# A change to a kernel

A Trainium2 kernel in Tile. Each change is traced through the code before it is run; then its result is given, and at the end why.

## The inputs

From the reference program:

~~~python
D_MODEL = 1024
BATCH = 1
SEQ = 512
DEPTH = 2
MLA_HEADS = 8
MLA_NOPE = 64
MLA_ROPE = 32
MLA_V = 64
MLA_Q_RANK = 256
MLA_KV_RANK = 128
ROPE_BASE = 10000.0
Q_BLOCK = 128
POS_MAX_OFFSET = 4096
MLSTM_HEADS = 4
MLSTM_DH = 64
MLSTM_CHUNK = 64
M_INIT = -1e30
SSD_HEADS = 4
SSD_HEADDIM = 64
SSD_GROUPS = 2
SSD_HPG = SSD_HEADS // SSD_GROUPS
SSD_STATE = 128
SSD_CONV = 5
SSD_CHUNK = 128
MLA_OUT = MLA_HEADS * MLA_V
MLSTM_W = MLSTM_HEADS * MLSTM_DH
SSD_INNER = SSD_HEADS * SSD_HEADDIM
MIX_WIDTH = MLA_OUT + MLSTM_W + SSD_INNER
SSD_CONV_DIM = SSD_INNER + 2 * SSD_GROUPS * SSD_STATE
IN_SIZES = (MLA_Q_RANK, MLA_KV_RANK, MLA_ROPE,
            MLSTM_W, MLSTM_W, MLSTM_W, MLSTM_W, 4 * MLSTM_HEADS,
            SSD_INNER, SSD_CONV_DIM, 2 * SSD_HEADS)
IN_WIDTH = sum(IN_SIZES)
N_GROUPS = 4
EXPERTS_PER_GROUP = 4
N_EXPERTS = N_GROUPS * EXPERTS_PER_GROUP
TOP_K = 2
D_EXPERT = 256
DEEPNORM_ALPHA = (2 * DEPTH) ** 0.25
DEEPNORM_BETA = (8 * DEPTH) ** -0.25
def setup_inputs(seed=0):
    out = dict(first_inputs(seed))
    for name, value in second_inputs(seed + 1).items():
        if name != "x":
            out[name + "_2"] = value
    return out
def setup_inputs(seed=0):
    import zlib
    import numpy as np
    out = dict(_drawn_inputs(seed))
    spreads = {}
    factors = {'mla_q_norm': 8.0,
     'mla_kv_norm': 8.0,
     'mlstm_norm': 8.0,
     'ssd_conv_b': 5.749,
     'ssd_d': 8.0,
     'ssd_norm': 6.686,
     'router_group_b': 7.279,
     'router_expert_b': 8.0,
     'norm_mix_w_2': 3.586,
     'gdn_norm_w_2': 17.921,
     'lru_conv_b_2': 8.977,
     'lru_gate_a_b_2': 198.424,
     'lru_gate_x_b_2': 53.082,
     'norm_mlp_w_2': 11.393,
     'final_norm_w_2': 22.054}
    for name, (base, spread) in spreads.items():
        noise = np.random.default_rng([zlib.crc32(name.encode()), seed]).standard_normal(out[name].shape)
        drawn = base * np.exp(spread * noise) if base else spread * noise
        out[name] = __import__('jax').numpy.asarray(drawn.astype(out[name].dtype))
    for name, factor in factors.items():
        out[name] = (out[name] * factor).astype(out[name].dtype)
    return out
~~~

## The kernel

This version passes the check below. Parts that the changes do not touch are left out, as marked.

~~~python
import math
from contextlib import ExitStack, contextmanager
import concourse.bass as bass
import concourse.tile as tile
from concourse import mybir
F32 = mybir.dt.float32
FR = mybir.dt.float32r
BF = mybir.dt.bfloat16
I32 = mybir.dt.int32
AF = mybir.ActivationFunctionType
OP = mybir.AluOpType
AX = mybir.AxisListType
P = 128
S = 512
NT = S // P
D = 1024
KD = D // P
NEG = -1e30
TCKW = dict(schedule_with_timeline_sim=True)
from itertools import chain as chain_
# ... lines 21 to 35 left out
    def rearrange(self, *a, **k):
        return HL(self.h.rearrange(*a, **k), self.l.rearrange(*a, **k))
# ... lines 38 to 47 left out
class Kernel:
    def __init__(self, tc, a, out, dbg=None, stage=None):
# ... lines 50 to 55 left out
        self.gate = []
# ... lines 57 to 65 left out
    def t(pool, tag, shape, dt=F32, bufs=None):
        kw = {} if bufs is None else {"bufs": bufs}
        return pool.tile(list(shape), dt, name=tag, tag=tag, **kw)
    def hl(self, pool, tag, shape, bufs=None):
        return HL(self.t(pool, tag + "h", shape, FR, bufs), self.t(pool, tag + "l", shape, FR, bufs))
    def ps(self, kind, shape, dt=F32):
        pool = self.banks[kind]
        n = 1
        for s in shape[1:]:
            n *= s
        full = pool.tile([P, 512], dt, name=kind, tag=kind)
        v = full[:shape[0], :n]
        if len(shape) == 3:
            v = v.rearrange("p (a b) -> p a b", b=shape[2])
        elif len(shape) == 4:
            v = v.rearrange("p (a b c) -> p a b c", b=shape[2], c=shape[3])
        return v
    PSUM = {"mix": dict(tr=1, dc=2, sm=3), "att": dict(tr=1, sc=2, pt=2, po=1),
            "moe": dict(tr=2, pg=1, py=1, ht=1, sm=1), "hyb": dict(tr=1, dc=1, sm=4), "mlp": dict(tr=2, dn=3)}
    def psum_for(self, phase):
        self.psx.close()
        for kind, n in self.PSUM[phase].items():
# ... lines 88 to 96 left out
    def split(self, dst, src, heng="act", leng="dve"):
        nc = self.nc
        if heng == "act":
            nc.scalar.copy(dst.h, src)
        elif heng == "pool":
            nc.gpsimd.tensor_scalar(dst.h, src, 1.0, None, op0=OP.mult)
        else:
            nc.vector.tensor_copy(dst.h, src)
        (nc.gpsimd if leng == "pool" else nc.vector).tensor_tensor(dst.l, src, dst.h, op=OP.subtract)
    def split_cols(self, perm, dst, src, heng, leng):
        if perm is None:
            return self.split(dst, src, heng, leng)
        d, s = (x.rearrange("p (g c) -> p g c", c=c) for x, c in ((dst, perm[0]), (src, perm[1])))
        for to, at, n in perm[2]:
# ... lines 111 to 127 stand in the diff
        h = self.t(pool, tag + "_h", [P, n], F32)
        y = self.t(pool, tag + "_y", [P, n], F32)
        v.tensor_scalar(h, x, 0.5 * scale, 0.5 * eps, op0=OP.mult, op1=OP.add)
        v.tensor_scalar(y.bitcast(I32), h.bitcast(I32), -0.5, 1597463007.0 - 2.0 ** 22 - 2.0 ** 31, op0=OP.mult, op1=OP.add)
        for it in range(3):
            to = out if it == 2 else y
            if n == 1:
# ... lines 135 to 151 left out
    def pump(self):
        while self.tasks:
# ... lines 154 to 161 left out
            self.loaded.append(t)
    def load(self, t, rings):
# ... lines 164 to 166 left out
        rings = list(rings)
        for r in rings:
            r.live += 1
        with self.tc.high_priority(self.ahead):
            for k0 in range(0, t.kt, 2 * per):
# ... lines 172 to 175 left out
                g = self.gate.pop(0) if self.gate else None
# ... lines 177 to 181 left out
                for src, at in t.segs:
                    n = src.shape[1]
                    s = src if t.kp else src[k0 * P:(k0 + m) * P]
                    s = s.rearrange("(p k) n -> p k n", p=P) if t.kp else s.rearrange("(k p) n -> p k n", p=P)
                    self.nc.sync.dma_start(rv[:, :, at:at + n], s)
# ... lines 187 to 208 left out
    def _consts(self, tmp):
# ... lines 210 to 213 left out
        self.ident = mk("ident", OP.is_equal)
# ... lines 215 to 222 left out
    def rope_tables(self):
# ... lines 224 to 226 left out
        with ExitStack() as x:
            w = self.pool(x, "rope", side="right")
            pi = self.t(w, "pi", [NT, P], I32)
            nc.sync.dma_start(pi, self.a["positions"].rearrange("b (t p) -> (b t) p", p=P))
            pf4 = self.t(w, "pf4", [NT, P])
            nc.vector.tensor_copy(pf4, pi)
            pp = self.ps("tr", [P, NT])
            nc.tensor.transpose(pp, pf4, self.ident[:NT, :NT])
# ... lines 235 to 237 left out
            for i, f in enumerate(INV_FREQ):
# ... lines 239 to 244 left out
            import numpy as np
            c1 = float(np.float32(6.28125))
            r = 2 * math.pi - c1
            c2 = float(np.float32(np.round(r * 2 ** 20) / 2 ** 20))
            c3 = float(np.float32(r - c2))
# ... lines 250 to 272 left out
            pt = self.ps("tr", [P, NT, P])
            for i in range(NT):
                nc.tensor.transpose(pt[:, i, :], tk[:, i, :], self.ident)
            self.ropeT = self.t(c, "ropeT", [P, S])
            nc.scalar.copy(self.ropeT, pt.rearrange("p t q -> p (t q)"))
    def to_T(self, dst, src, i, gc=None, bc=None, pool=None, rs=None):
        nc = self.nc
        for g in range(KD // 4):
            p = self.ps("tr", [P, 4, P])
            for j in range(4):
                f = 4 * g + j
                if rs is None:
                    nc.tensor.transpose(p[:, j, :], src[:, f * P:(f + 1) * P], self.ident)
                else:
                    nc.tensor.matmul(p[:, j, :], src[:, f * P:(f + 1) * P], rs, start=True, stop=True)
            d = dst[:, 4 * g:4 * g + 4, i * P:(i + 1) * P]
            if gc is None:
# ... lines 290 to 292 left out
            for j in range(4):
                f = 4 * g + j
                if bc is None:
                    nc.scalar.activation(d.h[:, j], p[:, j], AF.Copy, scale=gc[:, f:f + 1])
                    nc.vector.scalar_tensor_tensor(d.l[:, j], p[:, j], gc[:, f:f + 1], d.h[:, j], op0=OP.mult,
                                                   op1=OP.subtract)
                elif f in (3, 6, 7):
                    nc.scalar.activation(y[:, j], p[:, j], AF.Identity, scale=gc[:, f:f + 1], bias=bc[:, f:f + 1])
                else:
                    nc.vector.tensor_scalar(y[:, j], p[:, j], gc[:, f:f + 1], bc[:, f:f + 1], op0=OP.mult, op1=OP.add)
# ... lines 303 to 307 left out
    def tok_steps(self, xT, key, ncols, evac, kd=KD, ks=None, step=KD):
        w = self.take(key)
        ks = ks or list(range(kd))
# ... lines 311 to 335 left out
    def log1pexp(self, pool, tag, x, shape):
        nc, v = self.nc, self.nc.vector
        T = lambda s: self.t(pool, tag + s, shape)
        ab, z, z2, acc = T("a"), T("z"), T("s"), T("c")
        v.scalar_tensor_tensor(ab, x, -1.0, x, op0=OP.mult, op1=OP.max)
        nc.scalar.activation(ab, ab, AF.Exp, scale=-1.0)
# ... lines 342 to 351 left out
    def decay(self, pool, tag, mask, negrow, col, bufs=2):
        nc = self.nc
        p = self.ps("dc", [P, 4, P])
        for h in range(4):
            nc.tensor.transpose(p[:, h, :], negrow[:, h:h + 1].to_broadcast([P, P]), self.ident)
        w = self.t(pool, tag, [P, 4, P], bufs=bufs)
        nc.vector.tensor_tensor(w, mask[:, None, :].to_broadcast([P, 4, P]), p, op=OP.subtract)
        for h in range(4):
            nc.scalar.activation(w[:, h, :], w[:, h, :], AF.Exp, bias=col[:, h:h + 1])
        return w
    def moments(self, pool, r, sums, jk, eps, eng=None):
        nc, v = self.nc, self.nc.vector
        T = lambda tag: self.t(pool, tag, [P, 1], bufs=2)
        nm, ss, rs = T("lnnm"), T("lnss"), T("lnrs")
        if sums.shape[1] > 1:
            sm = T("lnsm")
# ... lines 368 to 370 left out
        nc.scalar.activation(jk, r, AF.Square, bias=nm, accum_out=ss)
# ... lines 372 to 378 left out
    def mixer_layer(self, l):
# ... lines 380 to 392 left out
        pr = self.par
        al, dtb = pr["al"], pr["dtb"]
        gbv = pr["gb"].rearrange("p (d k h) -> p d k h", d=2, k=2)
# ... lines 396 to 434 left out
        with ExitStack() as y:
            at = self.pool(y, f"att{l}")
# ... lines 437 to 460 left out
    def ssd_conv(self, l, m, XT):
        nc, a = self.nc, self.a
        cw = self.par["cw"]
# ... lines 464 to 482 left out
                pt = self.ps("tr", [P, 4, P])
# ... lines 484 to 488 left out
    def ssd_scan(self, l, m, mm_, Z):
# ... lines 490 to 492 left out
        dsk, gn = self.par["dsk"], self.par["sgn"]
# ... lines 494 to 567 left out
            pt = self.ps("tr", [P, 4, P])
# ... lines 569 to 571 left out
    def mlstm_gates(self, m, IG, Bc, Bt):
        nc, v = self.nc, self.nc.vector
        U = self.t(m, "U", [P, 2, 16])
# ... lines 575 to 581 left out
        dg = self.t(m, "dg", [32, 32])
# ... lines 583 to 623 left out
                pt = self.ps("tr", [P, 4, P])
# ... lines 625 to 632 left out
    def mlstm(self, l, m, XT):
# ... lines 634 to 658 left out
        for c in range(NT):
            if c == AT:
                self.proj_tok(XT, (l, "o"), 256, lambda i, p: nc.scalar.activation(To[:, i, :], p, AF.Tanh, scale=0.5))
# ... lines 662 to 714 left out
    def mla_in(self, l, m, tmp, XT):
        nc, a, v = self.nc, self.a, self.nc.vector
        gcol = self.par["gcol"]
# ... lines 718 to 725 left out
        pq = self.ps("tr", [P, 2, NT])
        ms = self.t(m, "ms", [P, 2, NT])
        for n, fs in enumerate(((0, 1), (2,))):
# ... lines 729 to 736 left out
        for n, fs in enumerate(((0, 1), (2,))):
            pr = self.ps("tr", [P, NT, P])
            for i in range(NT):
                nc.tensor.transpose(pr[:, i, :], rs[:, n, i:i + 1].to_broadcast([P, P]), self.ident)
            for f in fs:
                c = C[f]
                v.tensor_tensor(c, c, pr.rearrange("p t q -> p (t q)"), op=OP.mult)
                nc.scalar.activation(cT.h[:, f, :], c, AF.Copy, scale=gcol[:, f:f + 1])
                v.scalar_tensor_tensor(cT.l[:, f, :], c, gcol[:, f:f + 1], cT.h[:, f, :], op0=OP.mult, op1=OP.subtract)
    def rope_keys(self, m, KR):
# ... lines 747 to 756 left out
        pt = self.ps("tr", [P, NT, P])
        for i in range(NT):
            nc.tensor.transpose(pt[:, i, :], kr[:, i].rearrange("p j e -> p (j e)"), self.ident)
        self.KT = [self.hl(m, f"KT{j}", [P, 2, S]) for j in range(2)]
        src = pt[64:128].rearrange("p t q -> p (t q)")
        for K in self.KT:
            for e in range(2):
                self.split(HL(K.h[64:128, e], K.l[64:128, e]), src)
    def mla(self, l, m, yb, yc):
        nc, v = self.nc, self.nc.vector
        cT, KT = self.cT, self.KT
        scale = 96 ** -0.5
# ... lines 769 to 778 left out
        def keys(j):
            wk = W[j // 2][1]
            for e in range(2):
                at = (2 * j + e) % 4 * P
                p = self.ps("mm", [64, S])
                self.mm(p, wk[:, at:at + 64], cT[:, 2, :])
                self.split(HL(KT[j % 2].h[0:64, e], KT[j % 2].l[0:64, e]), p)
        def query(h):
            wq = W[h // 4][0]
            p = self.ps("mm", [P, S])
            at = h % 4 * P
            for k in range(2):
                self.mm(p, wq[k][:, at:at + P], cT[:, k, :], start=k == 0, stop=k == 1)
# ... lines 792 to 798 left out
        def scores(h, i):
# ... lines 800 to 803 left out
            v.tensor_scalar(mx, mx, -scale, None, op0=OP.mult)
            hd[h, i] = self.t(m, "pr", [P, S], bufs=2)
            nc.scalar.activation(hd[h, i], p, AF.Exp, bias=mx, scale=scale)
        def turn(h, i):
            pr = hd[h, i]
            pt = self.ps("pt", [P, 4, P])
            for k in range(4):
                nc.tensor.transpose(pt[:, k, :], pr[:, k * P:(k + 1) * P], self.ident)
# ... lines 812 to 836 left out
        for u in range(32 + 3):
            h, i = divmod(u, 4)
# ... lines 839 to 846 left out
            if 2 <= u < 34:
                turn(*divmod(u - 2, 4))
            if u >= 3:
                values(*divmod(u - 3, 4))
# ... lines 851 to 875 left out
    def moe_consts(self):
# ... lines 877 to 883 left out
        with ExitStack() as x:
# ... lines 885 to 895 left out
            nc.gpsimd.iota(tk[:, :, 0], pattern=[[0, NT]], base=0, channel_multiplier=1,
                           allow_small_or_imprecise_dtypes=True)
            nc.gpsimd.iota(tk[:, :, 1], pattern=[[P, NT]], base=0, channel_multiplier=0,
                           allow_small_or_imprecise_dtypes=True)
            nc.vector.tensor_copy(self.tokc, tk)
            self.tokp = self.t(c, "tokp", [P, 1])
# ... lines 902 to 921 stand in the diff
        rb = self.t(pool, "eth", [P, 256], bufs=2)[:, 0:KD * 20].rearrange("p (k n) -> p k n", n=20)
        pm = self.ps("ht", [P, 2, 20])
        for n, w in ((1, rb), (0, rw)):
            nc.vector.tensor_tensor(w, rw, gc[:, n * KD:(n + 1) * KD][:, :, None].to_broadcast([P, KD, 20]), op=OP.mult)
            s = self.t(pool, f"rs{n}", [P, 20])
            nc.vector.tensor_reduce(s, w.rearrange("p k n -> p n k"), axis=AX.X, op=OP.add)
            nc.tensor.matmul(pm[:, n], self.ones, s, start=True, stop=True)
        nc.vector.scalar_tensor_tensor(rw, pm[:, 0][:, None, :].to_broadcast([P, KD, 20]), -1.0 / D, rw,
                                       op0=OP.mult, op1=OP.add)
        nc.vector.tensor_tensor(bias, bias, pm[:, 1], op=OP.add)
    def expert(self, pool, parts, idx, store, n=CAP):
        nc, v = self.nc, self.nc.vector
        G = self.t(pool, "G", [P, D], bufs=4)
        self.rows.append(G)
# ... lines 936 to 939 left out
        for g in range(2):
            p = self.ps("tr", [P, 4, n])
            for j in range(4):
                nc.tensor.transpose(p[:, j, :], G[:n, 4 * g + j:D:KD], self.ident[:n, :n])
# ... lines 944 to 948 left out
            with parts[q] as w:
                for k in range(KD):
                    self.mm(pg[:, q * 256:(q + 1) * 256], GT[:, k, :], w[k], start=k == 0, stop=k == KD - 1)
        th = self.t(pool, "eth", [P, 256], bufs=2)[:n]
        nc.scalar.activation(th, pg[:, 0:256], AF.Tanh, scale=0.5)
        v.scalar_tensor_tensor(th, th, 1.0, pg[:, 0:256], op0=OP.add, op1=OP.mult)
# ... lines 955 to 960 stand in the diff
        hT = self.hl(pool, "hT", [P, 2, P], bufs=2)[:, :, 0:n]
        self.split(hT, pt)
        yield
        Y = self.t(pool, "Ye", [P, D], bufs=2)[:n]
        with parts[2] as w:
            for z in range(2):
# ... lines 967 to 994 left out
    def part_now(self, src, kt, ncols, raw, ring):
        raws, self.raws = self.raws, [raw]
        t = Task(None, None, [(src, 0)], kt, ncols, True)
# ... lines 998 to 1002 left out
    def route(self, pool, LG):
        nc, v = self.nc, self.nc.vector
        T = lambda tag, shape, dt=F32: self.t(pool, tag, shape, dt)
        G = 4 * NT
        b4 = lambda ap: ap[:, :, None].to_broadcast([P, ap.shape[1], 4])
        def top(tag, x):
            n = x.shape[1]
            t = T(tag + "t", [P, n, 4])
            m, mm = T(tag + "x", [P, n]), T(tag + "m", [P, n])
# ... lines 1012 to 1017 left out
        el = T("el", [P, G, 4])
        v.tensor_copy(el.rearrange("p (t g) e -> p t g e", g=4), LG[:, :, 4:20].rearrange("p t (g e) -> p t g e", e=4))
        m1, o1 = top("o1", el)
        e2 = T("e2", [P, G, 4])
# ... lines 1022 to 1025 left out
        ge = T("ge", [P, NT, 4])
        v.tensor_tensor(ge, gl, b4(gm), op=OP.subtract)
        nc.scalar.activation(ge, ge, AF.Exp)
        gp = T("gp", [P, NT])
        v.tensor_reduce(gp, ge, axis=AX.X, op=OP.add)
        v.reciprocal(gp, gp)
        w1, w2 = T("w1", [P, NT]), T("w2", [P, NT])
# ... lines 1033 to 1041 left out
        M = [T("M1", [P, NT, 16]), T("M2", [P, NT, 16])]
# ... lines 1043 to 1045 left out
        Mb = T("Mb", [P, NT, 16], BF)
# ... lines 1047 to 1054 left out
        PM = T("PM", [P, 16, NT + 2])
        q = T("q", [P, NT, 16])
        v.scalar_tensor_tensor(PM[:, :, 0:NT], pp[:, 0:NT].rearrange("p t e -> p e t"), 1.0,
                               Mb.rearrange("p t e -> p e t"), op0=OP.add, op1=OP.mult)
        PS = T("PS", [P, NT, 16])
        v.tensor_copy(PS, pp[:, 0:NT])
        ct = T("ct", [P, 16])
        v.tensor_copy(ct, pp[:, NT, :])
        cnt = T("cnt", [P, 1], I32)
        with nc.allow_low_precision("counts up to 512"):
            v.tensor_reduce(cnt, ct, axis=AX.X, op=OP.max)
        ov, oc = T("ov", [P, 16]), T("oc", [P, 16])
# ... lines 1067 to 1078 left out
        rows = []
        for n, m_ in enumerate(M):
            v.tensor_tensor(m_, m_, PS, op=OP.mult)
            r = T(f"row{n}", [P, NT], I32)
            with nc.allow_low_precision("whole numbers below 4096"):
                v.tensor_reduce(r, m_, axis=AX.X, op=OP.add)
            rows.append(r)
        return (w1, w2), rows, PM, cnt
    def overflow(self, l, pool, PM, raw, ring):
        nc, tc, a, v = self.nc, self.tc, self.a, self.nc.vector
        nc.sync.dma_start(self.PMd.rearrange("e p t -> p e t"), PM, allow_slow_non_contiguous=True)
        wg = a["expert_w_gate"][l].rearrange("e d f -> (e d) f")
        wu = a["expert_w_up"][l].rearrange("e d f -> (e d) f")
        wd = a["expert_w_down"][l].rearrange("e f d -> (e f) d")
# ... lines 1093 to 1119 left out
    def level_masks(self, room):
# ... lines 1121 to 1123 left out
        exact = dict(allow_small_or_imprecise_dtypes=True)
        j = room[:, 4, 0:1].bitcast(I32)
        nc.gpsimd.iota(j, pattern=[[0, 1]], base=0, channel_multiplier=1)
        ji, jf = room[:, 4, 8:13].bitcast(I32), room[:, 4, 16:21]
# ... lines 1128 to 1130 left out
        for n in range(5):
            b = 1 << n
            f, o = room[:, n % 2, 0:32], room[:, 2 + n % 2, 0:32]
# ... lines 1134 to 1140 left out
    def rms(self, pool, out, x, g, eps=1e-6, jk=None, eng=None):
# ... lines 1142 to 1150 left out
        if g is None:
            nc.scalar.activation(out, x, AF.Copy, scale=rs)
# ... lines 1153 to 1167 left out
    def hybrid(self, R, load_R, finish):
# ... lines 1169 to 1176 left out
        room = [R[:, j // 2, j % 2 * S:j % 2 * S + S] for j in range(6)]
        room, other = room[:4], room[4:]
# ... lines 1179 to 1181 left out
        dtb, al = self.par["dtb"][:, 0:4], self.par["al"][:, 0:4]
        def evac_z(q):
            def f(i, p):
                n = 256
                tz = self.t(me, "tz", [P, 256])[:, :n]
                nc.scalar.activation(tz, p[:, :n], AF.Tanh, scale=0.5)
                v.scalar_tensor_tensor(Z[:, i, n * q:n * q + n], tz, 1.0, p[:, :n], op0=OP.add, op1=OP.mult)
                if q:
                    v.tensor_copy(BA[:, 0, i, :], p[:, 256:260])
                    v.tensor_tensor(BA[:, 1, i, :], p[:, 260:264], dtb, op=OP.add)
# ... lines 1192 to 1194 left out
        cw = self.par["cw"]
# ... lines 1196 to 1200 left out
        def evac_qkv(f, p):
            ac = self.conv4(m, p, lambda k: cw[:, 12 * k + f:12 * k + f + 1], None)
            th = other[f % 2]
            nc.scalar.activation(th, ac, AF.Tanh)
            kind, h = divmod(f, 4)
            dst = (qT[:, h, :], kT[:, h, :], ac)[kind]
            v.scalar_tensor_tensor(dst, th, 1.0, ac, op0=OP.add, op1=OP.mult)
            pt = self.ps("tr", [P, 4, P])
            for c in range(NT):
                nc.tensor.transpose(pt[:, c, :], dst[:, c * P:(c + 1) * P], self.ident)
# ... lines 1211 to 1217 left out
        for n, nm in enumerate(("lru_gate_a_w_2", "lru_gate_x_w_2")):
# ... lines 1219 to 1221 left out
        lc = self.par["lc"]
        v.tensor_scalar(lc[:, 20:28], lc[:, 20:28], 0.5, None, op0=OP.mult)
        ap = lc[:, 28:32]
# ... lines 1225 to 1230 left out
        def evac_x(f, p):
            xr = self.conv4(m, p, lambda k: lc[:, 4 * k + f:4 * k + f + 1], lc[:, 16 + f:17 + f])
            tt = [other[f % 2], room[f]]
            for n in range(2):
                pg = self.ps("tr", [P, S])
# ... lines 1236 to 1256 left out
        nc.scalar.activation(LO, LO, AF.Sqrt, scale=-1.0)
# ... lines 1258 to 1315 left out
        def prep(c):
# ... lines 1317 to 1345 left out
            for n in range(1, 5):
                T = T1_(f"T32{c}")
# ... lines 1348 to 1363 left out
            T = T1_(f"T32{c}")
# ... lines 1365 to 1380 left out
            T = X64
# ... lines 1382 to 1393 left out
        def chain(c):
            cs, hs = slice(c * P, (c + 1) * P), slice(4 * c, 4 * c + 4)
            col = lambda x, h: x[:, 4 * c + h:4 * c + h + 1]
            QK, XTr = ready.pop(c)
            O = h4(vtm[:, c, :])
# ... lines 1399 to 1401 left out
            T, U = O, T2("U")
            if c > 0:
# ... lines 1404 to 1406 left out
                T = T2("T")
# ... lines 1408 to 1428 left out
            if c > 0:
                for h in range(4):
                    v.scalar_tensor_tensor(O[:, h], pa[:, h], col(rq, h), O[:, h], op0=OP.mult, op1=OP.add)
# ... lines 1432 to 1447 left out
        def evac_g(f, p):
            x2, w = (other, room[0:2], room[2:4])[f % 3]
# ... lines 1450 to 1452 left out
            nc.scalar.activation(w, w, AF.Tanh, scale=math.sqrt(2.0 / math.pi))
            v.scalar_tensor_tensor(w, w, 1.0, p, op0=OP.add, op1=OP.mult)
            v.scalar_tensor_tensor(LO[:, f, :], w, 0.5, LO[:, f, :], op0=OP.mult, op1=OP.mult)
        def others():
            yield from self.tok_steps(XT, ("z", 0), 256, evac_z(0), step=4)
            gn = self.par["sgn"][:, 0:P]
# ... lines 1459 to 1462 left out
        def chunk(c):
            yield from prep(c)
            while c > 0 and now[0] < there.get(c - 1, now[0] + 1):
# ... lines 1466 to 1476 left out
        def feed(c):
            pt = self.ps(("tr", "dc")[c % 2], [P, 4, P])
            for f in range(4):
                nc.tensor.transpose(pt[:, f, :], Z[:, c, f * P:(f + 1) * P], self.ident)
            self.split(mix[0][:, 0:4, c * P:(c + 1) * P], pt)
        def out_steps():
            mix.append(self.new_act())
# ... lines 1484 to 1488 left out
            for i in range(NT):
                while now[0] < fed.get(i, now[0] + 1):
# ... lines 1491 to 1508 left out
        with self.tc.manual_schedule(engines={mybir.EngineType.PE}):
            gs = {c: chunk(c) for c in range(NT)}
            due = {c: 0.0 for c in range(NT)}
            small = 0.0
            while gs:
                if small >= SMALL and between() is None:
                    small = 0.0
                for c in sorted(gs):
# ... lines 1517 to 1526 left out
                    if r[0]:
                        small = small + r[0] if r[0] < 0.8 else 0.0
                    break
                else:
                    if between() is None:
                        small = 0.0
# ... lines 1533 to 1570 left out
    def second(self):
        nc, a, v = self.nc, self.a, self.nc.vector
        with ExitStack() as c:
            rp = self.pool(c, "res2")
            R = self.t(rp, "R", [P, NT, D])
# ... lines 1576 to 1585 left out
            self.bcast_load(g, a["norm_mlp_w_2"][0], D)
            g2 = self.t(rp, "lg2", [P, D])
            self.bcast_load(g2, a["final_norm_w_2"], D)
# ... lines 1589 to 1607 left out
    def plan(self):
        a, T = self.a, []
        add = lambda *z, **k: T.append(Task(*z, **k))
        for l in range(2 if self.stage != "second" else 0):
            w = a["w_in"][l]
            col = lambda at, n: [(w[:, at:at + n], 0)]
            add((l, "C"), "m", [(w[:, 1440:1712], 0), (w[:, 2480:2488], 272), (w[:, 384:416], 280)], KD, 312)
            for j in range(3):
                add((l, "cv", j), "m", col(1712 + 256 * j, 256), KD, 256)
            for j in range(2):
                add((l, "a", j), "m", col(256 * j, 256 - 128 * j), KD, 256 - 128 * j)
            for j in range(2):
                add((l, "qk", j), "m", col(416 + 256 * j, 256), KD, 256)
            add((l, "v"), "m", col(928, 256), KD, 256)
            add((l, "o"), "m", col(1184, 256), KD, 256)
            for h in range(2):
                add((l, "uq", h), "m", [(a["mla_w_uq"][l][:, h * 384:(h + 1) * 384], 0)], 2, 512,
                    perm=(128, 96, [(0, 0, 96), (96, 80, 16), (112, 64, 16)]))
                add((l, "ukv", h), "m", [(a["mla_w_ukv"][l][:, h * 512:(h + 1) * 512], 0)], 1, 512)
            for q in range(4):
                add((l, "out", q), "m" if q < 2 else "x", [(a["w_out"][l][:, q * 256:(q + 1) * 256], 0)], KD, 256)
            for e in range(17):
                if e < 16:
                    add((l, "g", e), "x", [(a["expert_w_gate"][l, e], 0)], KD, 256, kp=True)
                    add((l, "u", e), "x", [(a["expert_w_up"][l, e], 0)], KD, 256, kp=True)
                if e > 0:
                    add((l, "d", e - 1), "x", [(a["expert_w_down"][l, e - 1], 0)], 2, D, kp=True)
        w = a["w_in_2"][0]
# ... lines 1636 to 1638 left out
        for n, at in (("lx", 2056), ("lg", 2568)):
            for j in range(2):
                add((n, j), "m", [(w[:, at + 256 * j:at + 256 * j + 256], 0)], KD, 256)
            if n == "lx":
                add(("z", 0), "m", [(w[:, 1536:1792], 0)], KD, 256)
        for q in range(4):
            add(("out2", q), "m", [(a["w_out_2"][0][:, q * 256:(q + 1) * 256], 0)], KD, 256)
        w1, w2 = a["w_ff1_2"][0], a["w_ff2_2"][0]
# ... lines 1647 to 1654 left out
        return T
    def run(self):
        nc, a = self.nc, self.a
        with ExitStack() as ctx:
            self.cpool = self.pool(ctx, "const")
            self.ppool = self.pool(ctx, "par")
# ... lines 1661 to 1671 left out
            with ExitStack() as c2:
                xp = self.pool(c2, "x0", bufs=4, side="right")
                xt = []
                with self.tc.high_priority():
                    for i in range(NT):
                        xt.append(self.t(xp, "xt", [P, D]))
# ... lines 1678 to 1681 left out
                if self.stage == "second":
                    g = self.t(xp, "lg", [P, D], bufs=1)
                    self.bcast_load(g, a["norm_mix_w_2"][0], D)
                for i in range(NT):
                    src = xt[i]
                    if self.stage == "second":
                        nc.sync.dma_start(self.X2d[i * P:(i + 1) * P, :], src)
                        src = self.t(xp, "nrm", [P, D], bufs=2)
                        self.rms(xp, src, xt[i], g)
# ... lines 1691 to 1700 stand in the diff
                    self.moe_consts()
                    for l in range(2):
                        self.layer(l)
# ... lines 1704 to 1736 stand in the diff
        self.new_act = lambda: self.hl(pool, "actT", [P, KD, S])
        return self.new_act()
    def layer(self, l):
        nc, tc, a, v = self.nc, self.tc, self.a, self.nc.vector
        mixT = self.mixer_layer(l)
        self.ctx.close()
        tok = lambda i: slice(i * P, (i + 1) * P)
        with ExitStack() as c:
            mo = self.pool(c, f"moe{l}")
            R = self.t(mo, "R", [P, NT, D])
            src = a["x"][0] if l == 0 else self.X2d
            for i in range(NT):
                nc.sync.dma_start(R[:, i], src[tok(i), :])
            if l:
                gb = [self.t(mo, "Ye", [P, D], bufs=2) for _ in range(2)]
                for t, n in zip(gb, ("ln2_g", "ln2_b")):
                    self.bcast_load(t, a[n][l - 1], D)
                for i in (1, 0, 2, 3):
                    e = nc.gpsimd if i % 2 else v
                    e.tensor_tensor(R[:, i], R[:, i], gb[0], op=OP.mult)
                    e.tensor_tensor(R[:, i], R[:, i], gb[1], op=OP.add)
            halves = lambda: self.t(mo, "raw", [P, 2 * UNIT]).rearrange("p (z d) -> p z d", z=2)
            gb = halves()
            gb = [gb[:, z] for z in range(2)]
            for t, n in zip(gb, ("ln1_g", "ln1_b")):
                self.bcast_load(t, a[n][l], D)
            self.psum_for("moe")
            rw, bias, gc = self.router_weights(l, mo)
# ... lines 1765 to 1769 left out
            sums = self.t(mo, "sums", [P, NT, 4])
            LG = self.t(mo, "LG", [P, NT, 20])
            def fin(i, q, p):
                r = R[:, i, q * 256:(q + 1) * 256]
                v.scalar_tensor_tensor(r, r, 2 ** 0.5, p, op0=OP.mult, op1=OP.add, accum_out=sums[:, i, q:q + 1])
                if q == 1 and i == 0:
                    self.router_fold(mo, rw, bias, gc)
                if q < 3:
                    return
                xt = self.t(mo, "Ye", [P, D], bufs=2)
                for g in range(2):
                    p = self.ps("tr", [P, 4 * P])
                    for j in range(4):
                        f = 4 * g + j
                        nc.tensor.transpose(p[:, j * P:(j + 1) * P], R[:, i, f * P:(f + 1) * P], self.ident)
                    (nc.vector.tensor_copy if g else nc.scalar.copy)(xt[:, g * 512:(g + 1) * 512], p)
                r = R[:, i]
                nm, rs = self.moments(mo, r, sums[:, i], self.t(mo, "G", [P, D], bufs=4), 1e-5)
                u = self.t(mo, "G", [P, D], bufs=4)
                v.scalar_tensor_tensor(u, r, nm, gb[0], op0=OP.add, op1=OP.mult)
                for k in range(KD):
                    nc.tensor.matmul(pl[:, i, :], xt[:, k * P:(k + 1) * P], rw[:, k], start=k == 0, stop=k == KD - 1)
                v.scalar_tensor_tensor(LG[:, i], pl[:, i], rs, bias, op0=OP.mult, op1=OP.add)
                v.scalar_tensor_tensor(r, u, rs, gb[1], op0=OP.mult, op1=OP.add)
# ... lines 1794 to 1797 left out
            x2 = ExitStack()
            raw2 = Ring(self.pool(x2, f"yraw{l}", bufs=4, side="right"), 4)
            self.rows = rows_in = []
            ord_ = [self.raw0, raw1] + [raw2] * 4 + [self.raw0, raw1]
            self.gate = [{'N': None, 'R': R[:, 3]}.get(z) if z in 'NR' else (lambda e=int(z): rows_in[e]) for z in 'NNNNRR1122']
            self.set_phase("x", ord_ + [Ring(mo, 1)], [self.ring0] * 4 + [ring1] * 2, [("act", "pool")])
# ... lines 1804 to 1826 stand in the diff
                    next(ex[s])
                for z in (1, 2, 3):
                    if s - z in ex:
                        next(ex[s - z])
            if l == 1:
                gb = halves()
# ... lines 1833 to 1838 stand in the diff
            ring2 = Ring(self.pool(x2, f"oring{l}", bufs=4, side="right"), 4)
            with tc.If(n > CAP):
                self.overflow(l, mo, PM, raw1, ring2)
            x2.close()
            x1.close()
            XT = self.open_act()
            Yg = [self.t(mo, tag, [P, D], bufs=n) for tag, n in [("GTl", 2)] * 2 + [("G", 4)] * 4 + [("GTh", 2)] * 2 * l]
# ... lines 1846 to 1849 left out
            for i in range(NT):
                for j in range(2):
                    nc.gpsimd.indirect_dma_start(out=Yg[i][j], out_offset=None, in_=self.Yd,
                                                 in_offset=bass.IndirectOffsetOnAxis(ap=rows[j][:, i:i + 1], axis=0))
            self.gate = [Yg[3][0]] * 2
            for i in range(NT):
                r = R[:, i]
                if l == 0 or i < 2:
                    v.scalar_tensor_tensor(r, Yg[i][0], wts[0][:, i:i + 1], r, op0=OP.mult, op1=OP.add)
                    v.scalar_tensor_tensor(r, Yg[i][1], wts[1][:, i:i + 1], r, op0=OP.mult, op1=OP.add,
                                           accum_out=sums[:, i, 0:1])
                else:
                    for hf in range(2):
                        py = self.ps(("pg", "py")[hf], [P, 512])
                        hs = slice(hf * 512, (hf + 1) * 512)
                        for j in range(2):
                            nc.tensor.matmul(py, dg[:, j, i], Yg[i][j][:, hs], start=j == 0, stop=j == 1)
                        v.scalar_tensor_tensor(r[:, hs], py, 1.0, r[:, hs], op0=OP.mult, op1=OP.add,
                                               accum_out=sums[:, i, hf:hf + 1])
                nm, rs = self.moments(mo, r, sums[:, i, 0:1 if l == 0 or i < 2 else 2], Yg[i][0], 0.5e-5, nc.gpsimd if i < 2 and l == 0 else v)
                xh = Yg[i][1]
                if l == 0:
                    v.tensor_tensor(nm, nm, rs, op=OP.mult)
                    nc.scalar.activation(xh, r, AF.Identity, scale=rs, bias=nm)
                    nc.sync.dma_start(self.X2d[tok(i), :], xh)
                    self.to_T(XT, xh, i, gc=gc[:, 0:KD], bc=gc[:, KD:2 * KD], pool=mo)
                    continue
                v.scalar_tensor_tensor(xh, r, nm, gb[0], op0=OP.add, op1=OP.mult)
                v.scalar_tensor_tensor(r, xh, rs, gb[1], op0=OP.mult, op1=OP.add)
                rs = self.rms(mo, None, r, None, jk=Yg[i][0])
                rd = self.t(mo, "ehh", [P, 2, P], bufs=2)[:, 0]
                nc.scalar.activation(rd, self.ident, AF.Copy, scale=rs)
                nc.sync.dma_start(self.X2d[tok(i), :], r)
                self.dump("x2_1", r, i)
                self.to_T(XT, r, i, gc=gc, pool=mo, rs=rd)
# ... lines 1885 to 1897 stand in the diff
    import concourse.bacc as bacc
# ... lines 1899 to 1906 stand in the diff
    with tile.TileContext(nc, **TCKW) as tc:
        Kernel(tc, a, out).run()
    r = run_bass_kernel_spmd(nc, [arrays], core_ids=[0])
    return r.results[0]["out_0_dram"]
~~~

## The check

Each version is built for the chip and then run in the instruction-level simulator with its race detector on. The run must end, and the outputs must be finite and agree with the reference within bounds. A version can fail by a data race, a semaphore race, a deadlock, NaN or inf, wrong values, a read of memory that it has not written, or a refusal by the build. The simulator fills memory that was never written with NaN and refuses most reads of bytes that still belong to an earlier tile. Tile gives a tile its slot at its first write; tiles of one tag take their slots in the order in which the code first writes them, while other ready work may be reordered; a deadlock over slots is found when the kernel is built.

## Change 1, to the kernel above

~~~diff
--- before.py
+++ after.py
@@ -111,17 +111,6 @@
             self.split(HL(d.h[:, :, to:to + n], d.l[:, :, to:to + n]), s[:, :, at:at + n], heng, leng)
     def bcast_load(self, tile_, src, n):
         self.nc.sync.dma_start(tile_, bass.AP(tensor=src.tensor, offset=src.offset, ap=[[0, P], [1, n]]))
-    def cols(self, pool, tag, rows, n, room=None):
-        r = self.t(pool, "colr", [P, P])[:n]
-        at = 0
-        for src in rows:
-            self.nc.sync.dma_start(r[at:at + src.shape[0], :], src)
-            at += src.shape[0]
-        p = self.ps("tr", [P, n])
-        self.nc.tensor.transpose(p, r, self.ident[:n, :n])
-        c = self.t(pool, tag, [P, room or n])[:, :n]
-        self.nc.vector.tensor_copy(c, p)
-        return c
     def rsqrt(self, pool, tag, out, x, n, scale=1.0, eps=0.0, eng=None):
         v = self.nc.vector
         w = self.t(pool, tag + "_w", [P, n], F32)
@@ -902,20 +891,13 @@
             nc.vector.tensor_copy(self.tokp, tk[:, 0, 0:1])
         nc.vector.memset(self.onesb, 1.0)
     def router_weights(self, l, pool):
-        nc, a = self.nc, self.a
+        nc, src = self.nc, self.a[f"router{l}"]
         rw = self.t(pool, "rw", [P, KD, 20])
-        nc.sync.dma_start(rw[:, :, 0:4], a["router_group_w"][l].rearrange("(k p) g -> p k g", p=P),
-                          allow_slow_non_contiguous=True)
-        for g in range(4):
-            nc.sync.dma_start(rw[:, :, 4 + 4 * g:8 + 4 * g], a["router_expert_w"][l, g].rearrange("(k p) e -> p k e", p=P),
-                              allow_slow_non_contiguous=True)
+        nc.sync.dma_start(rw.rearrange("p k n -> p (k n)"), src[:, 0:KD * 20])
         bias = self.t(pool, "rb", [P, 20])
-        self.bcast_load(bias[:, 0:4], a["router_group_b"][l], 4)
-        self.bcast_load(bias[:, 4:20], a["router_expert_b"][l], 16)
+        nc.sync.dma_start(bias, src[:, KD * 20:KD * 20 + 20])
         gc = self.t(pool, "rg", [P, 2 * KD])
-        for n, z in enumerate("gb"):
-            nc.sync.dma_start(gc[:, n * KD:(n + 1) * KD], a["ln1_" + z][l].rearrange("(k p) -> p k", p=P),
-                              allow_slow_non_contiguous=True)
+        nc.sync.dma_start(gc, src[:, KD * 20 + 20:])
         return rw, bias, gc
     def router_fold(self, pool, rw, bias, gc):
         nc = self.nc
@@ -955,6 +937,7 @@
         hh = self.t(pool, "ehh", [P, 2, P], bufs=2)[:n]
         v.scalar_tensor_tensor(hh.rearrange("t f p -> t p f"), th.rearrange("t (p f) -> t p f", f=2), 0.5,
                                pg[:, 256:512].rearrange("t (p f) -> t p f", f=2), op0=OP.mult, op1=OP.mult)
+        self.last = hh[:, 0, :]
         pt = self.ps("ht", [P, 2, n])
         for f in range(2):
             nc.tensor.transpose(pt[:, f, :], hh[:, f, :], self.ident[:n, :n])
@@ -1691,10 +1674,12 @@
                     self.to_T(self.actT, src, i)
             if self.stage == "second":
                 self.params(2)
+                self.params_done()
                 with ExitStack() as x:
                     self.level_masks(self.t(self.pool(x, "lvw"), "lvw", [P, KD, P]))
             else:
                 self.params(0)
+                self.params_done()
                 with ExitStack() as c1:
                     self.cpool1 = self.pool(c1, "const1")
                     self.rope_tables()
@@ -1704,33 +1689,15 @@
             self.second()
             self.psx.close()
     def params(self, l):
-        a, m = self.a, self.ppool
         self.par = r = {}
-        def row(tag, n, width, src):
-            r[tag] = self.t(m, tag, [P, width])
-            self.bcast_load(r[tag][:, 0:n], src, n)
-        fp = lambda ap: ap.rearrange("(f p) -> f p", p=P)
-        if l < 2:
-            row("gb", 16, 16, a["mlstm_gate_bias"][l])
-            row("dtb", 8, 8, a["ssd_dt_bias"][l])
-            row("al", 8, 8, a["ssd_a_log"][l])
-            row("dsk", 4, 4, a["ssd_d"][l])
-            r["cw"] = self.cols(m, "cw", [a["ssd_conv_w"][l].rearrange("k (f p) -> (k f) p", p=P),
-                                          fp(a["ssd_conv_b"][l])], 36, 48)
-            r["gcol"] = self.cols(m, "gcol", [fp(a["mla_q_norm"][l]), fp(a["mla_kv_norm"][l])], 3, 32)
-            row("sgn", 256, 256, a["ssd_norm"][l])
-            row("mng", 256, 256, a["mlstm_norm"][l])
-        else:
-            row("dtb", 4, 8, a["gdn_dt_bias_2"][0])
-            row("al", 4, 8, a["gdn_A_log_2"][0])
-            r["cw"] = self.cols(m, "cw", [a["gdn_conv_w_2"][0].rearrange("k (f p) -> (k f) p", p=P)], 48, 48)
-            row("sgn", P, 256, a["gdn_norm_w_2"][0])
-            r["lc"] = self.cols(m, "gcol", [a["lru_conv_w_2"][0].rearrange("k (f p) -> (k f) p", p=P),
-                                            fp(a["lru_conv_b_2"][0]),
-                                            a["lru_gate_a_b_2"][0].rearrange("(f b) j -> f (b j)", b=2),
-                                            a["lru_gate_x_b_2"][0].rearrange("(f b) j -> f (b j)", b=2),
-                                            fp(a["lru_a_param_2"][0])], 32, 32)
-        self.nc.vector.tensor_scalar(r["cw"], r["cw"], 0.5, None, op0=OP.mult)
+        width = dict(dtb=8, al=8, sgn=256, cw=48, gcol=32, lc=32, gc=16)
+        at = 0
+        for tag, n in ROWS[l]:
+            r[tag] = self.t(self.ppool, "gcol" if tag == "lc" else tag, [P, width.get(tag, n)])[:, 0:n]
+            self.nc.sync.dma_start(r[tag], self.a[f"small{l}"][:, at:at + n])
+            at += n
+    def params_done(self):
+        self.nc.vector.tensor_scalar(self.par["cw"], self.par["cw"], 0.5, None, op0=OP.mult)
     def open_act(self):
         self.actx = ExitStack()
         pool = self.pool(self.actx, "act", side="right")
@@ -1804,23 +1771,19 @@
             wts, rows, PM, cnt = self.route(mo, LG)
             n = nc.values_load(cnt[0:1, 0:1], min_val=0, max_val=S)
             ex = {}
-            fp = lambda ap: ap.rearrange("(f p) -> f p", p=P)
+            if l:
+                dg = self.t(mo, "dg", [P, 2, NT, P])
             store = lambda e: lambda y: nc.sync.dma_start(self.Yd[e * CAP:e * CAP + CAP, :], y)
             for s in range(16 + 4):
                 if s == 8 and l == 0:
                     self.level_masks(self.t(mo, "GTh", [P, KD, P], bufs=2))
                 if s == 0:
                     self.pat = [("act", "dve")]
-                if s == 10:
-                    if l == 0:
-                        gc = self.cols(self.ppool, "gc2", [fp(a["ln2_g"][l]), fp(a["ln2_b"][l])], 2 * KD)
-                    else:
-                        gc = self.cols(self.ppool, "gc2", [fp(a["norm_mix_w_2"][0])], KD, 2 * KD)
-                        dg = self.t(mo, "dg", [P, 2, NT, P])
-                        for j in range(2):
-                            for i in range(NT):
-                                nc.scalar.activation(dg[:, j, i], self.ident, AF.Copy, scale=wts[j][:, i:i + 1])
+                if s == 1:
                     self.params(l + 1)
+                if l and 4 <= s < 12:
+                    j, i = divmod(s - 4, NT)
+                    nc.scalar.activation(dg[:, j, i], self.ident, AF.Copy, scale=wts[j][:, i:i + 1])
                 if s < 16:
                     idx = self.slot_ids(mo, PM[:, s, :], 0, "idx")
                     ex[s] = self.expert(mo, [self.part((l, z, s)) for z in "gud"], idx, store(s))
@@ -1833,6 +1796,9 @@
                 gb = [gb[:, z] for z in range(2)]
                 for t, nm in zip(gb, ("ln2_g", "ln2_b")):
                     self.bcast_load(t, a[nm][l], D)
+            gc = self.par["gc"]
+            self.params_done()
+            self.gate = [self.last] * 2
             self.set_phase("m", [self.raw0], [self.ring0], [("act", "dve")])
             x2.close()
             x2 = ExitStack()
@@ -1885,13 +1851,33 @@
             self.actT = XT
 def NCv_col(x):
     return x
-NAMES = ['x', 'positions', 'w_in', 'mla_q_norm', 'mla_kv_norm', 'mla_w_uq', 'mla_w_ukv', 'mlstm_gate_bias',
-         'mlstm_norm', 'ssd_conv_w', 'ssd_conv_b', 'ssd_dt_bias', 'ssd_a_log', 'ssd_d', 'ssd_norm', 'w_out', 'ln1_g',
-         'ln1_b', 'router_group_w', 'router_group_b', 'router_expert_w', 'router_expert_b', 'expert_w_gate',
-         'expert_w_up', 'expert_w_down', 'ln2_g', 'ln2_b', 'norm_mix_w_2', 'w_in_2', 'gdn_conv_w_2', 'gdn_A_log_2',
-         'gdn_dt_bias_2', 'gdn_norm_w_2', 'lru_conv_w_2', 'lru_conv_b_2', 'lru_gate_a_w_2', 'lru_gate_a_b_2',
-         'lru_gate_x_w_2', 'lru_gate_x_b_2', 'lru_a_param_2', 'w_out_2', 'norm_mlp_w_2', 'w_ff1_2', 'w_ff2_2',
-         'final_norm_w_2']
+NAMES = ['x', 'positions', 'w_in', 'mla_w_uq', 'mla_w_ukv', 'w_out', 'ln1_g', 'ln1_b', 'expert_w_gate', 'expert_w_up',
+         'expert_w_down', 'ln2_g', 'ln2_b', 'norm_mix_w_2', 'w_in_2', 'lru_gate_a_w_2', 'lru_gate_x_w_2', 'w_out_2',
+         'norm_mlp_w_2', 'w_ff1_2', 'w_ff2_2', 'final_norm_w_2']
+ROWS = [[("gb", 16), ("dtb", 8), ("al", 8), ("dsk", 4), ("sgn", 256), ("mng", 256), ("cw", 36), ("gcol", 3)]] * 2
+ROWS = [ROWS[0], ROWS[1] + [("gc", 2 * KD)],
+         [("dtb", 4), ("al", 4), ("sgn", P), ("cw", 48), ("lc", 32), ("gc", KD)]]
+def layouts(x):
+    import numpy as np
+    row = lambda z: np.tile(np.reshape(z, (1, -1)), (P, 1))
+    col = lambda *z: np.concatenate([np.reshape(y, (-1, P)) for y in z]).T
+    out = {}
+    for l in range(2):
+        small = [row(x[n][l]) for n in ("mlstm_gate_bias", "ssd_dt_bias", "ssd_a_log", "ssd_d", "ssd_norm", "mlstm_norm")]
+        small += [col(x["ssd_conv_w"][l], x["ssd_conv_b"][l]), col(x["mla_q_norm"][l], x["mla_kv_norm"][l])]
+        if l:
+            small.append(col(x["ln2_g"][0], x["ln2_b"][0]))
+        out[f"small{l}"] = np.concatenate(small, 1)
+        w = np.concatenate([x["router_group_w"][l]] + list(x["router_expert_w"][l]), 1)
+        w = w.reshape(KD, P, 20).transpose(1, 0, 2).reshape(P, KD * 20)
+        out[f"router{l}"] = np.concatenate([w, row(x["router_group_b"][l]), row(x["router_expert_b"][l]),
+                                            col(x["ln1_g"][l], x["ln1_b"][l])], 1)
+    gates = [np.reshape(x[n][0], (4, P)) for n in ("lru_gate_a_b_2", "lru_gate_x_b_2")]
+    out["small2"] = np.concatenate([row(x["gdn_dt_bias_2"][0]), row(x["gdn_A_log_2"][0]), row(x["gdn_norm_w_2"][0]),
+                                    col(x["gdn_conv_w_2"][0]),
+                                    col(x["lru_conv_w_2"][0], x["lru_conv_b_2"][0], *gates, x["lru_a_param_2"][0]),
+                                    col(x["norm_mix_w_2"][0])], 1)
+    return {n: np.ascontiguousarray(z) for n, z in out.items()}
 _OUT = ((1, S, D), "float32")
 def kernel(**inputs):
     import numpy as np
@@ -1899,8 +1885,8 @@
     from concourse.bass_utils import run_bass_kernel_spmd
     nc = bacc.Bacc("TRN2", target_bir_lowering=False, num_devices=1)
     arrays, a = {}, {}
-    for name in NAMES:
-        x = np.ascontiguousarray(inputs[name])
+    inputs = {n: np.asarray(z) for n, z in inputs.items()}
+    for name, x in [(n, np.ascontiguousarray(inputs[n])) for n in NAMES] + list(layouts(inputs).items()):
         arrays[f"in_{name}_dram"] = x
         a[name] = nc.dram_tensor(f"in_{name}_dram", x.shape, mybir.dt.from_np(x.dtype), kind="ExternalInput").ap()
     out = nc.dram_tensor("out_0_dram", _OUT[0], F32, kind="ExternalOutput").ap()
~~~

### Trace

1. The hunks in order.
   - `cols` goes: tag `colr` [P,P], a "tr" PSUM tile and a PE transpose per call.
   - `router_weights`: three DMAs from a new DRAM tensor `router{l}` fill `rw`, `rb`, `rg`.
   - `expert`: `self.last = hh[:, 0, :]`, a handle on tag `ehh` (bufs=2).
   - `run`: `params_done()` after `params(0)` and `params(2)`.
   - `params`: one DMA per tag from `small{l}`; the 0.5 on `cw` moves to `params_done`.
   - `layer`: `dg` is made before the expert loop and filled at s=4..11; `params(l + 1)` moves from s=10 to s=1; `gc2` goes.
   - After the loop: `gc = self.par["gc"]`, `params_done()`, `self.gate = [self.last] * 2`.
   - Host: `NAMES` shrinks; `ROWS`, `layouts` and the input loop are new.

2. Router layout. `router_expert_w[l]` was indexed by g as (D, 4). Concatenating `router_group_w[l]` with its four entries on axis 1 gives [1024, 20], with group g at columns 4+4g..8+4g, the old placement. `reshape(KD, P, 20).transpose(1, 0, 2)` puts row k·128+p at [p,k,:], which is "(k p) g -> p k g". The width is 160+20+16 = 196. `src[:, 0:160]` fills `rw`, `src[:, 160:180]` fills the bias, and `src[:, 180:]` is 16 columns for `gc` [P, 16]. `col(ln1_g, ln1_b)` gives column k = elements k·128+p, with g in 0..7 and b in 8..15. `router_fold` reads `gc[:, n * KD:(n + 1) * KD]` with n=0 as gain and n=1 as bias, so this agrees.

3. Small layouts for l=0 and l=1. Sums follow `ROWS[0]`: gb 16, dtb 8, al 8, dsk 4, sgn 256, mng 256, cw 36, gcol 3. `layouts` joins gate_bias, dt_bias, a_log, d, ssd_norm, mlstm_norm, then conv, then the two MLA norms, in the same order. `ssd_conv_w` is 5×768, so 30 rows of 128, plus 6 for the bias: 36, with row k·6+f as the old rearrange gave. q_norm gives 2 rows and kv_norm 1. For l=1, `gc` appends ln2_g[0] and ln2_b[0], 16 columns at the end.
   Which layer consumes that? Layer 0 calls `params(1)` and wants `ln2_g[l]` with l=0. The index 0 is right.

4. Layout for small2. ROWS[2]: dtb 4, al 4, sgn 128, cw 48, lc 32, gc 8. `layouts` gives dt_bias, A_log, norm, conv, then lc, then norm_mix. `gdn_conv_w_2[0]` supplied the 48 rows before. lc: conv 16, conv_b 4, gate_a 4, gate_x 4, a_param 4 = 32, and `lc[:, 20:28]` and `lc[:, 28:32]` in `hybrid` meet gates and a_param. Old "(f b) j -> f (b j)" with b=2 is a row-major reshape to (4, 128), which `np.reshape(x[n][0], (4, P))` repeats.
   Do narrower views break a reader? `hybrid` uses `[:, 0:4]` of dtb and al and `[:, 0:P]` of sgn. Each is inside the view, and columns past them, unwritten in the new tiles, are not read in the printed code.

5. Tags and sizes across layers. `width.get(tag, n)` gives cw 48, gcol 32, lc 32 under tag "gcol", gc 16, dtb and al 8, sgn 256. Each tag has one size for every l. `colr` (512 bytes a partition) disappears, and `gc` replaces `gc2` at 64 bytes. Space shrinks.

6. DMA legality. Destinations are SBUF tiles of P partitions or views of a column prefix; sources are DRAM rows with a contiguous last dim, 12 bytes for gcol up to 1024 bytes for sgn. The Trainium skill's DMA page warns that a non-contiguous last dim becomes one descriptor per element; that does not arise here. fp32 to fp32 needs no cast, as SP's hardware path requires. `rw.rearrange("p k n -> p (k n)")` merges adjacent dims. These loads need no transpose, so losing `cols` removes a PSUM "tr" use and its copy together; no printed caller of `cols` remains.

7. `params(l + 1)` at s=1: is layer l's `self.par` still needed? The mixer has returned from `mixer_layer(l)` before the loop. Expert, route and `slot_ids` as printed take nothing from `self.par`. The new DMA into, say, `cw` comes after every mixer read in code order, so Tile orders it on those reads. At l=1 the new `gc` tile follows the old one, whose last reads were the layer-0 `to_T` calls, long before. No cycle: those readers do not depend on the new DMA.

8. The 0.5 factor. Start: `params(0)`, `params_done`, once. Layer 0: `params(1)` at s=1, `params_done` after the loop, once. Layer 1 likewise for `params(2)`. The mixer and `hybrid` read cw only afterwards. VectorE scaling SBUF in place with an immediate is legal. All 36 or 48 columns of the view were written. Closed by `nc.vector.tensor_scalar(self.par["cw"], ...)`.

9. `gc` name. `fin` closes over `gc` and calls `router_fold(mo, rw, bias, gc)` at q=1, i=0. That happens before `route`, while `gc` is still the router's; the rebinding follows the loop. After it, layer 0 uses `gc[:, 0:KD]` and `gc[:, KD:2 * KD]` of 16 columns; layer 1 passes an 8-column `gc`, indexed `gc[:, f:f + 1]` with f up to 7.

10. `dg` by hand, NT=4. s=4: (0,0). s=7: (0,3). s=8: (1,0). s=11: (1,3). All eight blocks are written. The reader is `dg[:, j, i]` for i = 2, 3 in layer 1 only. `wts` comes from `route` before the loop, and `self.ident` exists. ScalarE with a [P,1] scale from SBUF is the same instruction as before, only spread out. The tile call before `dg`'s first write takes no slot until s=4.

11. The gate. The tail of the loop has s up to 19 and steps older generators, so `self.last` ends as expert 15's `hh`; each expert sets it after the write by `scalar_tensor_tensor`. Are those bytes written? `hh` is `[:n]` and the op covers both f and all p, so `hh[:, 0, :]` is written over n partitions.
   Could the slot be reused before the gate reads it? `ehh` has two slots. The next `ehh` tiles come from `overflow`'s experts or, in layer 1, `rd`. `self.gate` is assigned just before `set_phase("m", ...)`, and the printed x-phase sets its gate in the same place. If loading starts inside `set_phase`, the pops precede any later `ehh`. The bodies of `set_phase` and `pump` are left out, so that point cannot be fully closed.

12. How many pops? `load` runs `for k0 in range(0, t.kt, 2 * per)` and pops per chunk. Layer 0's next task is (1,"C"), 312 columns, kt=8. The line forming `per` is left out; with `UNIT` taken as 1024, per would be 3 and the chunks k0=0 and 6, exactly two pops. Leftover gates are overwritten by `self.gate = [Yg[3][0]] * 2`. A pop inside `overflow`'s first load would still precede that expert's own `hh`.
   Does the gate create a cycle? It makes a weight load wait on expert 15's `hh`, which depends on x-phase weights loaded earlier, not on the new "m" load. The experts ahead do not wait for it.
   Is the operand's shape acceptable? Earlier gates are [P, D] views, this one is [n, 128] with n = CAP. The line that uses `g` (177 to 181) is left out, so a full-partition or wide read cannot be excluded; CAP is not printed either. No printed line shows such a read.

13. Host names. `layouts` reads keys that the old NAMES held, and the loop stores both sets under `in_{name}_dram`. Printed reads of `a[...]` in the kept code (`ln2_g`, `norm_mix_w_2`, `lru_gate_a_w_2`, `positions`, `norm_mlp_w_2`) remain in NAMES. `np.asarray` runs before `layouts`, and float32 stays float32 through tile, reshape and concatenate. `ROWS` uses P and KD, defined at the top; the second binding builds on the first and has three entries.

14. Weighing. Layouts, order of `cw` scaling, tile reuse at s=1 and the `dg` fill all close on printed lines. The riskiest access is the gated read of `self.last`: its data is written by `scalar_tensor_tensor` before the list is set, and `self.gate = [self.last] * 2` stands directly ahead of `set_phase`. What remains is an unseen shape or late pop, giving a build refusal or a slot deadlock. The forecast is a pass.

Verdict before the run: it passes the check (chance of passing: 82 in 100).

### Result

The version passed the check. It also gave the right result on a Trainium2 chip.

## Why change 1 passed

A near version read memory that it had not written, or went out of bounds:

~~~text
RuntimeError: Attempt to read data for sbuf tensor cw_208 (id: 33) accessed memory that's partially uninitialized
~~~

From that version to this one:

~~~diff
--- before.py
+++ after.py
@@ -1694,6 +1694,6 @@
         at = 0
         for tag, n in ROWS[l]:
-            r[tag] = t = self.t(self.ppool, "gcol" if tag == "lc" else tag, [P, width.get(tag, n)])
-            self.nc.sync.dma_start(t[:, 0:n], self.a[f"small{l}"][:, at:at + n])
+            r[tag] = self.t(self.ppool, "gcol" if tag == "lc" else tag, [P, width.get(tag, n)])[:, 0:n]
+            self.nc.sync.dma_start(r[tag], self.a[f"small{l}"][:, at:at + n])
             at += n
     def params_done(self):
~~~

The most fragile place is the in-place scaling in `params_done`: `tensor_scalar(self.par["cw"], self.par["cw"], 0.5, None, op0=OP.mult)` reads everything that the handle covers. For l = 0 and 1 the tile is wider than its data. `width` gives `cw` 48 columns, while `ROWS` and the DMA from `small{l}` give 36.

The passing version takes `[:, 0:n]` before storing the handle, so DMA and scaling both cover exactly 36 columns.

The near version stored the whole tile in `r[tag]` and sliced only the DMA destination. Its scaling therefore read 12 unwritten columns, 48 bytes in each partition. The message names `cw_208` and says "partially uninitialized", which fits. The message does not name the instruction; the scaling is the likely reader. Only l = 2 fills all 48 columns.

The rule is the check's and the message's: a VectorE read such as this scaling must cover only written bytes. In the earlier kernel `cols` protected the same scaling by returning `self.t(pool, tag, [P, room or n])[:, :n]`. This change removes `cols`, so the slice was put back in `params`.

The short tiles of `ROWS[2]`, `dtb`, `al`, `sgn` and `gc`, have printed readers that take their own slices. The chip run of the passing version gave the right result; the near version on a chip is not run.

The trace in hindsight. Step 8 decided it: "All 36 or 48 columns of the view were written" is exactly what separates the two versions, and step 4 checked the narrower readers. Recounted: 30 + 6 = 36 columns for `cw`, 160 + 20 + 16 = 196 for the router, 16 + 4 + 4 + 4 + 4 = 32 for `lc`, eight `dg` blocks over s = 4 to 11. 

Steps 11 and 12 rested on left-out lines: when the gate is popped, its use of `g`, and a guessed `UNIT` of 1024. The pass settles that the [n, 128] gate operand builds and causes no slot deadlock, but does not confirm the guessed pop count. The final step ranked that gate as riskiest, although the `cw` handle was the place where a near version broke.

To carry over. When a helper that returned a trimmed view of a padded tile is replaced by direct loads, compare the columns each load writes with the columns its stored handle exposes. Do this for every layer that shares the tag, and check in-place operations over the whole handle first.
